# A change to a kernel

A Trainium2 kernel in Tile for eight cores. Each change is traced through the code before it is run; then its result is given, and at the end why.

## The inputs

From the reference program:

~~~python
D_MODEL = 2048
BATCH = 1
SEQ = 256
DEPTH = 1
N_MIXERS = 2
EPS = 1e-6
ML_HEADS = 8
ML_DQK = 128
ML_DV = 256
ML_CHUNK = 64
GATE_CAP = 15.0
SW_HEADS = 32
SW_KV_HEADS = 4
SW_HEAD_DIM = 64
SW_WINDOW = 128
SW_BLOCK = 128
D_FF = 5632
CONV_WIDTH = 3
kernel_name = "hybrid_mlstm_swa_convffn_adaln"
_drawn_inputs = setup_float32
def setup_float32(seed: int = 0) -> dict:
    key = jax.random.key(0)
    ks = jax.random.split(key, 24)
    D, F = D_MODEL, D_FF
    H = ML_HEADS
    ml_in = 2 * H * ML_DQK + 2 * H * ML_DV + 2 * H
    sw_in = (SW_HEADS + 2 * SW_KV_HEADS) * SW_HEAD_DIM
    def nrm(k, shape, scale):
        return jax.random.normal(k, shape, jnp.float32) * scale
    f_bias = jnp.linspace(3.0, 6.0, H, dtype=jnp.float32)
    gate_bias = jnp.concatenate([nrm(ks[4], (H,), 0.1), f_bias + nrm(ks[5], (H,), 0.1)])
    return {
        "x": nrm(ks[0], (BATCH, SEQ, D), 1.0),
        "c": nrm(ks[1], (BATCH, D), 1.0),
        "l0_w_mod": nrm(ks[2], (D, 6 * D), 0.5 * D ** -0.5),
        "l0_b_mod": nrm(ks[3], (6 * D,), 0.01),
        "l0_w_in": nrm(ks[6], (D, ml_in), D ** -0.5),
        "l0_gate_bias": gate_bias,
        "l0_h_norm": 1.0 + nrm(ks[7], (H * ML_DV,), 0.02),
        "l0_w_out": nrm(ks[8], (H * ML_DV, D), (H * ML_DV) ** -0.5),
        "l0_w_up": nrm(ks[9], (D, 2 * F), D ** -0.5),
        "l0_conv_w": nrm(ks[10], (CONV_WIDTH, 2 * F), CONV_WIDTH ** -0.5),
        "l0_conv_b": nrm(ks[11], (2 * F,), 0.01),
        "l0_w_down": nrm(ks[12], (F, D), F ** -0.5),
        "l1_w_mod": nrm(ks[13], (D, 6 * D), 0.5 * D ** -0.5),
        "l1_b_mod": nrm(ks[14], (6 * D,), 0.01),
        "l1_w_qkv": nrm(ks[15], (D, sw_in), D ** -0.5),
        "l1_q_norm": 1.0 + nrm(ks[16], (SW_HEAD_DIM,), 0.02),
        "l1_k_norm": 1.0 + nrm(ks[17], (SW_HEAD_DIM,), 0.02),
        "l1_sinks": nrm(ks[18], (SW_HEADS,), 1.0),
        "l1_w_out": nrm(ks[19], (SW_HEADS * SW_HEAD_DIM, D), (SW_HEADS * SW_HEAD_DIM) ** -0.5),
        "l1_w_up": nrm(ks[20], (D, 2 * F), D ** -0.5),
        "l1_conv_w": nrm(ks[21], (CONV_WIDTH, 2 * F), CONV_WIDTH ** -0.5),
        "l1_conv_b": nrm(ks[22], (2 * F,), 0.01),
        "l1_w_down": nrm(ks[23], (F, D), F ** -0.5),
    }
def setup_float32(seed=0):
    import zlib
    import numpy as np
    out = dict(_drawn_inputs(seed))
    spreads = {}
    factors = {'l0_b_mod': 4.938, 'l0_h_norm': 78.974, 'l0_conv_b': 87.613}
    for name, (base, spread) in spreads.items():
        noise = np.random.default_rng([zlib.crc32(name.encode()), seed]).standard_normal(out[name].shape)
        drawn = base * np.exp(spread * noise) if base else spread * noise
        out[name] = __import__('jax').numpy.asarray(drawn.astype(out[name].dtype))
    for name, factor in factors.items():
        out[name] = (out[name] * factor).astype(out[name].dtype)
    return out
def setup_inputs():
    return {k: jnp.asarray(v).astype(jnp.bfloat16) for k, v in setup_float32(0).items()}
~~~

## The kernel

This version passes the check below.

~~~python
import concourse.bass as bass
import concourse.tile as tile
from concourse import mybir
from concourse.masks import make_identity
BF = mybir.dt.bfloat16
F32 = mybir.dt.float32
ACT = mybir.ActivationFunctionType
ALU = mybir.AluOpType
D = 2048
S = 256
NH = 8
DK = 128
DV = 256
FF = 5632
FC = FF // 8
KT = D // 128
EPS = 1e-6
CAP = 15.0
GROUPS = [list(range(8))]
def input_shard_spec():
    return {}
def kernel(tc, ins, outs):
    nc = tc.nc
    with nc.allow_non_contiguous_dma(reason="per-core column slices"), nc.allow_low_precision(
        reason="bf16 operands"
    ):
        _body(tc, nc, ins, outs[0])
def _body(tc, nc, ins, out):
    x_d = ins["x"]
    w_mod = ins["l0_w_mod"]
    w_in = ins["l0_w_in"]
    w_out = ins["l0_w_out"]
    w_up = ins["l0_w_up"]
    w_down = ins["l0_w_down"]
    pe, act, dve, pool, sp = nc.tensor, nc.scalar, nc.vector, nc.gpsimd, nc.sync
    ET = mybir.EngineType
    with (
        tc.sbuf_pool(name="per", bufs=1) as per,
        tc.sbuf_pool(name="wk", bufs=2) as wk,
        tc.sbuf_pool(name="wmp", bufs=3) as wmp,
        tc.psum_pool(name="pm", bufs=5) as pm,
        tc.psum_pool(name="pt", bufs=3) as pt,
        tc.manual_schedule(engines={ET.PE, ET.Activation, ET.DVE, ET.Pool, ET.SP}),
    ):
        def P(shape, dt, name):
            return per.tile(shape, dt, name=name)
        ev0 = P([128, 8, 4], F32, "ev0")
        ev1 = [P([128, 8, 2, 128], BF, f"ev1_{h}") for h in range(2)]
        UC = [128, 129]
        NU = [2 * c + 2 for c in UC]
        ev2 = [P([128, 8, NU[h]], BF, f"ev2_{h}") for h in range(2)]
        evs = P([128, 8, 2], BF, "evs")
        PIECES = [(0, 0, 256), (1, 0, 192), (1, 192, 64)]
        ev3 = [P([128, 8, n], BF, f"ev3_{i}") for i, (_, _, n) in enumerate(PIECES)]
        ev4 = [P([128, 8, 256], BF, f"ev4_{t}") for t in range(2)]
        shared = [ev0, *ev1, *ev2, evs, *ev3, *ev4]
        history = []
        last = [4]
        def load(dst, src, depth=4):
            depth = last[0] = max(depth, last[0] - 1)
            i = sp.dma_start(out=dst, in_=src)
            if len(history) >= depth:
                tc.add_manual_dep(i.ins, history[-depth], mybir.DependencyInfo(
                    mybir.DependencyClass.Sync, mybir.DependencyReason.DATA), reason="bounded load queue")
            history.append(i.ins.name)
        c16 = P([16, 128], BF, "c16")
        act.dma_start(out=c16[:], in_=ins["c"][0, :].rearrange("(k p) -> k p", p=128))
        xr = per.tile([128, 2, D], BF, name="xr", tag="big8")
        def load_x(t):
            for h in range(2):
                load(xr[:, t, h * 1024:(h + 1) * 1024], x_d[0, t * 128:(t + 1) * 128, h * 1024:(h + 1) * 1024])
        load_x(0)
        load_x(1)
        pid = nc.partition_id(engines=[ET.SP, ET.Pool, ET.DVE])
        act.preload_act_table_set("natural_log_exp_and_others")
        wmod_v = w_mod.rearrange("(k p) (s n) -> p k s n", p=128, s=6)
        def load_mod(seg, step=4, depth=None):
            w = wmp.tile([128, KT, 256], BF, name=f"wm{seg}", tag="wm")
            k = 0
            while k < KT:
                n = KT - k if KT - k == 4 else step
                load(w[:, k:k + n, :], wmod_v[:, k:k + n, seg, bass.ds(pid * 256, 256)], depth or {4: 4, 2: 5}[step])
                k += n
            return w
        wsc1 = load_mod(1)
        wsh1 = load_mod(0)
        idb = P([128, 128], BF, "idb")
        make_identity(nc, idb[:])
        st = P([14, 128], BF, "st")
        pool.dma_start(out=st[0:12, :], in_=ins["l0_b_mod"].rearrange("(s n) -> s n", s=6)[:, bass.ds(pid * 256, 256)]
                       .rearrange("s (j p) -> s j p", p=128))
        pool.dma_start(out=st[12:14, :], in_=ins["l0_h_norm"][bass.ds(pid * 256, 256)].rearrange("(j p) -> j p", p=128))
        gb = P([128, 2], BF, "gb")
        pool.dma_start(out=gb[:], in_=ins["l0_gate_bias"].rearrange("(a h) -> a h", h=8)[:, bass.ds(pid, 1)]
                       .rearrange("a h -> (a h)").partition_broadcast(128))
        xs = P([128, 2, 256], BF, "xs")
        for t in range(2):
            pool.tensor_copy(xs[:, t, :], xr[:, t, bass.ds(pid * 256, 256)])
        epst = P([128, 1], F32, "epst")
        dve.memset(epst[:], EPS)
        idf = P([128, 128], F32, "idf")
        make_identity(nc, idf[:])
        maskT = P([128, 128], BF, "maskT")
        dve.memset(maskT[:], 0.0)
        pool.affine_select(out=maskT[:], in_=maskT[:], compare_op=ALU.is_ge, fill=-30000.0,
                           base=0, pattern=[[1, 128]], channel_multiplier=-1)
        tri = P([128, 128], F32, "tri")
        dve.memset(tri[:], 1.0)
        pool.affine_select(out=tri[:], in_=tri[:], compare_op=ALU.is_ge, fill=0.0,
                           base=0, pattern=[[1, 128]], channel_multiplier=-1)
        zer = P([128, 512], BF, "zer")
        dve.memset(zer[:], 0.0)
        win_v = w_in.rearrange("(k p) n -> p k n", p=128)
        NV = 272
        win = per.tile([128, KT * 784], BF, name="win", tag="win")
        wvg = win[:, 0:KT * NV].rearrange("p (k n) -> p k n", k=KT)
        wqk = win[:, KT * NV:KT * (NV + 256)].rearrange("p (k a n) -> p k a n", k=KT, a=2)
        wo = win[:, KT * (NV + 256):KT * 784].rearrange("p (k n) -> p k n", k=KT)
        load(wvg[:, :, 256:272], win_v[:, :, 6144:6160])
        for k in range(0, KT, 2):
            load(wvg[:, k:k + 2, 0:256], win_v[:, k:k + 2, bass.ds(2048 + pid * 256, 256)], 7)
        win_qk = win_v[:, :, 0:2048].rearrange("p k (a n) -> p k a n", a=2)
        for k in range(0, KT, 4):
            for a in range(2):
                load(wqk[:, k:k + 4, a, :], win_qk[:, k:k + 4, a, bass.ds(pid * 128, 128)])
        for k in range(0, KT, 4):
            load(wo[:, k:k + 4, :], win_v[:, k:k + 4, bass.ds(4096 + pid * 256, 256)])
        wout = P([128, KT, 256], BF, "wout")
        wout_v = w_out.rearrange("(k p) n -> p k n", p=128)
        for k, n in ((0, 3), (3, 3), (6, 3), (9, 3), (12, 4)):
            load(wout[:, k:k + n, :], wout_v[:, k:k + n, bass.ds(pid * 256, 256)], 5)
        wmg1 = load_mod(2, 2)
        wsc2 = load_mod(4, 4, 9)
        wu = P([128, KT, 2, FC], BF, "wu")
        wup_v = w_up.rearrange("(k p) (a n) -> p k a n", p=128, a=2)
        for k in range(0, KT, 2):
            for a in range(2):
                load(wu[:, k:k + 2, a, 0:256], wup_v[:, k:k + 2, a, bass.ds(pid * FC, 256)], 5)
        wsh2 = load_mod(3)
        for a in range(2):
            for k in range(0, KT, 2):
                load(wu[:, k:k + 2, a, 256:FC], wup_v[:, k:k + 2, a, bass.ds(pid * FC + 256, FC - 256)])
        wd = per.tile([128, 6, D], BF, name="wd", tag="win")
        wmg2 = load_mod(5)
        for k in range(6):
            lo = 64 if k == 5 else 0
            for h in range(1 if lo else 2):
                w = D if lo else D // 2
                load(wd[lo:128, k, h * w:(h + 1) * w],
                     w_down[bass.ds(pid * FC + k * 128, 128 - lo), h * w:(h + 1) * w])
        v1 = P([128, 2, 256], BF, "v1")
        aT = P([128, 6, S], BF, "aT")
        onesb = P([128, 1], BF, "onesb")
        onesf = P([128, 128], F32, "onesf")
        negf = P([1, 128], BF, "negf")
        with tc.collective(replica_groups=GROUPS, shared_outs=[b[:] for b in shared], sems=14) as cc:
            sems = list(cc.sems)
            def exchange(dst, src, pattern, rearrange=False):
                sem = sems.pop(0)
                kw = dict(rearrange=pattern) if rearrange else dict(repeat=pattern)
                cc.remote_dma_broadcast_einops(dst, src, remote_sem=sem, **kw)
                cc.wait_inc(sem, 16, acquire=[dst])
            pc = pt.tile([128, 16], BF, name="pc", tag="t")
            pe.transpose(pc[:], c16[:], idb[0:16, 0:16])
            ce = wk.tile([128, 16], F32, name="ce")
            act.activation(ce[:], pc[:], ACT.Exp, scale=-1.0)
            dve.tensor_scalar(ce[:], ce[:], 1.0, None, ALU.add)
            dve.reciprocal(ce[:], ce[:])
            sc = P([128, 16], BF, "sc")
            scf = P([128, 16], F32, "scf")
            dve.tensor_tensor(scf[:], ce[:], pc[:], ALU.mult)
            dve.tensor_copy(sc[:], scf[:])
            dve.memset(onesf[:], 1.0)
            dve.memset(onesb[:], 1.0)
            dve.memset(negf[:], -1.0)
            dve.memset(aT[0:64, 5, :], 0.0)
            xnT = P([128, KT, S], BF, "xnT")
            def warm(n):
                pw = pt.tile([128, 512], F32, name="pw", tag="t")
                for _ in range(n):
                    pe.matmul(pw[:], idb[:], zer[:], start=True, stop=True)
            def gemv_start(w):
                ps = [pt.tile([128, 1], F32, name="pg", tag="t") for _ in range(2)]
                for g in range(4):
                    gemv_part(ps, w, g)
                return ps
            def gemv_part(ps, w, g):
                for j in range(2):
                    for k in range(4 * g, 4 * g + 4):
                        pe.matmul(ps[j][:], w[:, k, j * 128:(j + 1) * 128], sc[:, k:k + 1], start=k == 0, stop=k == KT - 1)
            def gemv_end(ps, dst, seg):
                for j in range(2):
                    b = cols[:, seg * 2 + j:seg * 2 + j + 1]
                    if j:
                        act.activation(dst[:, j:j + 1], ps[j][:], ACT.Identity, bias=b)
                    else:
                        dve.tensor_scalar(dst[:, j:j + 1], ps[j][:], b, None, ALU.add)
            def gemv(w, dst, seg):
                gemv_end(gemv_start(w), dst, seg)
            def squares(t):
                ss = wk.tile([128, 2], F32, name="ss")
                for h in range(2):
                    junk = wk.tile([128, D // 2], BF, name="junk", bufs=1)
                    act.activation(junk[:], xr[:, t, h * 1024:(h + 1) * 1024], ACT.Square, accum_out=ss[:, h:h + 1])
                return ss
            def root(ss):
                s1 = wk.tile([128, 1], F32, name="s1")
                dve.tensor_tensor(s1[:], ss[:, 0:1], ss[:, 1:2], ALU.add)
                act.activation(s1[:], s1[:], ACT.Ln, scale=1.0 / D, bias=epst[:])
                act.activation(s1[:], s1[:], ACT.Exp, scale=-0.5)
                return s1
            def normalise(t, h, s1):
                dve.tensor_scalar(xr[:, t, h * 512:(h + 1) * 512], xr[:, t, h * 512:(h + 1) * 512], s1[:], None, ALU.mult)
            def trans(t, k):
                px = pt.tile([128, 4, 128], BF, name="px", tag="t")
                for i in range(4):
                    pe.transpose(px[:, i, :], xr[:, t, (k + i) * 128:(k + i + 1) * 128], idb[:])
                return px
            def evac_x(t, g, px, eng=dve):
                dst = xnT[:, 4 * g:4 * g + 4, t * 128:(t + 1) * 128]
                if eng is act:
                    act.activation(dst, px[:], ACT.Copy)
                else:
                    dve.tensor_copy(dst, px[:])
            cols = P([128, 14], F32, "cols")
            pst = pt.tile([128, 14], BF, name="pst", tag="t")
            warm(6)
            pe.transpose(pst[:], st[:], idb[0:14, 0:14])
            s1 = root(squares(0))
            dve.tensor_copy(cols[:], pst[:])
            dve.tensor_scalar(cols[:, 2:4], cols[:, 2:4], 1.0, None, ALU.add)
            dve.tensor_scalar(cols[:, 8:10], cols[:, 8:10], 1.0, None, ALU.add)
            ss1 = squares(1)
            for g in range(4):
                normalise(0, g, s1)
            pxs0 = []
            for g in range(4):
                pxs0.append(trans(0, 4 * g))
                if g == 2:
                    s1 = root(ss1)
                if g > 0:
                    evac_x(0, g - 1, pxs0[g - 1])
            for g in range(4):
                normalise(1, g, s1)
                if g == 0:
                    evac_x(0, 3, pxs0[3])
            mine0 = P([128, 4], F32, "mine0")
            pg0 = gemv_start(wsc1)
            pg1 = [pm.tile([128, 1], F32, name="pg", tag="m") for _ in range(2)]
            for g in range(4):
                evac_x(1, g, trans(1, 4 * g), act if g in (1, 3) else dve)
                if g == 0:
                    gemv_end(pg0, mine0[:, 2:4], 1)
                if g < 3:
                    gemv_part(pg1, wsh1, g)
            gemv_part(pg1, wsh1, 3)
            gemv_end(pg1, mine0[:, 0:2], 0)
            warm(6)
            exchange(ev0[:], mine0[:], "R p f -> S p R f")
            ccol = P([44, 128], BF, "ccol")
            pool.memset(ccol[:], 0.0)
            for j in range(4):
                src = (ins["l0_conv_w"][j] if j < 3 else ins["l0_conv_b"]).rearrange("(a f) -> a f", a=2)
                r0 = j * 11
                pool.dma_start(out=ccol[r0:r0 + 10, :], in_=src[:, bass.ds(pid * FC, 640)].rearrange("a (t p) -> a t p", p=128))
                pool.dma_start(out=ccol[r0 + 10:r0 + 11, :], in_=src[:, bass.ds(pid * FC + 640, 64)])
            hmT = xnT
            def modulate(eng, dst, src, k):
                r, j = k // 2, k % 2
                if eng is act:
                    act.activation(dst, src, ACT.Identity, scale=ev0[:, r, 2 + j:3 + j], bias=ev0[:, r, j:j + 1])
                else:
                    eng.tensor_scalar(dst, src, ev0[:, r, 2 + j:3 + j], ev0[:, r, j:j + 1], ALU.mult, ALU.add)
            pv = [pm.tile([128, NV], F32, name=f"pv{t}", tag="m") for t in range(2)]
            for k in range(KT):
                modulate(act if k % 3 == 2 else dve, hmT[:, k, :], xnT[:, k, :], k)
                for t in range(2):
                    pe.matmul(pv[t][:], hmT[:, k, t * 128:(t + 1) * 128], wvg[:, k, :], start=k == 0, stop=k == KT - 1)
            gq = P([128, 2, 2], F32, "gq")
            for t in range(2):
                dve.tensor_tensor(gq[:, t, :], pv[t][:, 256:272].rearrange("p (a h) -> p a h", a=2)[:, :, bass.ds(pid, 1)]
                                  .rearrange("p a h -> p (a h)"), gb[:], ALU.add)
            pq = [pm.tile([128, S], F32, name=f"pq{a}", tag="m") for a in range(2)]
            def qk_proj(u0, u1):
                for u in range(u0, u1):
                    for a in range(2):
                        for k in range(2 * u, 2 * u + 2):
                            pe.matmul(pq[a][:], wqk[:, k, a, :], hmT[:, k, :], start=k == 0, stop=k == KT - 1)
            qk_proj(0, 4)
            gf = gq[:].rearrange("p t c -> p (t c)")
            ge = P([128, 4], F32, "ge")
            act.activation(ge[:], gf, ACT.Exp, scale=-2.0 / CAP)
            dve.tensor_scalar(ge[:], ge[:], 1.0, None, ALU.add)
            dve.reciprocal(ge[:], ge[:])
            gc = P([128, 2, 2], F32, "gc")
            dve.tensor_scalar(gc[:].rearrange("p t c -> p (t c)"), ge[:], 2 * CAP, -CAP, ALU.mult, ALU.add)
            ef = P([128, 2], F32, "ef")
            act.activation(ef[:], gc[:, :, 1], ACT.Exp, scale=-1.0)
            nlf = P([128, 2], F32, "nlf")
            act.activation(nlf[:], ef[:], ACT.Ln, bias=1.0)
            for t in range(2):
                act.activation(v1[:, t, :], pv[t][:, 0:256], ACT.Copy)
            pcs = pt.tile([128, 2], F32, name="pcs", tag="t")
            pe.matmul(pcs[:, 0:1], tri[:], nlf[:, 0:1], start=True, stop=True)
            pe.matmul(pcs[:, 1:2], tri[:], nlf[:, 1:2], start=True, stop=False)
            pe.matmul(pcs[:, 1:2], onesf[:], nlf[:, 0:1], start=False, stop=True)
            acol = P([128, 2], F32, "acol")
            dve.tensor_tensor(acol[:], pcs[:], gc[:, :, 0], ALU.add)
            nF = P([128, 2], F32, "nF")
            dve.tensor_copy(nF[:], pcs[:])
            qk_proj(4, 5)
            par = pt.tile([1, 256], F32, name="par", tag="t")
            for t in range(2):
                pe.transpose(par[:, t * 128:(t + 1) * 128], acol[:, t:t + 1], idf[:])
            mrow = P([1, 256], BF, "mrow")
            dve.tensor_tensor_scan(out=mrow[:], data0=zer[0:1, 0:256], data1=par[:], initial=0.0, op0=ALU.max, op1=ALU.max)
            qk_proj(5, 7)
            dms = {}
            for t, s in ((0, 0), (1, 0), (1, 1)):
                pdm = pt.tile([128, 128], F32, name="pdm", tag="t")
                if s == t:
                    pe.matmul(pdm[:], idb[:], maskT[:], start=True, stop=False)
                pe.matmul(pdm[:], negf[:], mrow[:, t * 128:(t + 1) * 128], start=s != t, stop=True)
                dm = P([128, 128], F32, f"dm{t}{s}")
                act.activation(dm[:], pdm[:], ACT.Exp, bias=acol[:, s:s + 1])
                dms[t, s] = dm
            pcl = pt.tile([128, 2, 2], BF, name="pcl", tag="t")
            for t in range(2):
                pe.transpose(pcl[:, t, 0:1], mrow[:, t * 128:(t + 1) * 128], idb[0:1, 0:1])
            em = P([128, 2], F32, "em")
            dve.tensor_tensor(em[:], nF[:], pcl[:, :, 0], ALU.subtract)
            act.activation(em[:], em[:], ACT.Exp)
            qk_proj(7, 8)
            qT = P([128, S], BF, "qT")
            kT = P([128, S], BF, "kT")
            act.activation(qT[:], pq[0][:], ACT.Copy)
            dve.tensor_scalar(kT[:], pq[1][:], DK ** -0.5, None, ALU.mult)
            ccols = P([128, 44], F32, "ccols")
            pcc = pt.tile([128, 44], BF, name="pcc", tag="t")
            pe.transpose(pcc[:], ccol[:], idb[0:44, 0:44])
            dve.tensor_copy(ccols[:], pcc[:])
            wsum = P([128, 11], F32, "wsum")
            dve.tensor_tensor(wsum[:], ccols[:, 0:11], ccols[:, 11:22], ALU.add)
            wneg = P([128, 11, 2], F32, "wneg")
            dve.tensor_scalar(wneg[:, :, 0], wsum[:], -1.0, None, ALU.mult)
            dve.tensor_scalar(wneg[:, :, 1], ccols[:, 0:11], -1.0, None, ALU.mult)
            dve.tensor_tensor(wsum[:], wsum[:], ccols[:, 22:33], ALU.add)
            po = [pm.tile([128, 2, 128], F32, name="po", tag="m")]
            def o_proj(t, u0, u1):
                for u in range(u0, u1):
                    j, k = u // KT, u % KT
                    pe.matmul(po[t][:, j, :], wo[:, k, j * 128:(j + 1) * 128], hmT[:, k, t * 128:(t + 1) * 128],
                              start=k == 0, stop=k == KT - 1)
            o_proj(0, 0, 10)
            ptl = {}
            for t, s in ((0, 0), (1, 0), (1, 1)):
                psc = pt.tile([128, 128], F32, name="psc", tag="t")
                pe.matmul(psc[:], kT[:, s * 128:(s + 1) * 128], qT[:, t * 128:(t + 1) * 128], start=True, stop=True)
                w = P([128, 128], BF, f"ptl{t}{s}")
                dve.tensor_tensor(w[:], dms[t, s][:], psc[:], ALU.mult)
                ptl[t, s] = w
            o_proj(0, 10, 24)
            pn = [pm.tile([128, 256], F32, name=f"pn{t}", tag="m") for t in range(2)]
            pden = pt.tile([128, 2], F32, name="pden", tag="t")
            ssq = P([128, 2], F32, "ssq")
            for t in range(2):
                for s in range(t + 1):
                    pe.matmul(pden[:, t:t + 1], ptl[t, s][:], onesb[:], start=s == 0, stop=s == t)
            for t in range(2):
                for s in range(t + 1):
                    pe.matmul(pn[t][:], ptl[t, s][:], v1[:, s, :], start=s == 0, stop=s == t)
            o_proj(0, 24, 32)
            rd = P([128, 2], F32, "rd")
            dve.scalar_tensor_tensor(rd[:], pden[:], -1.0, em[:], ALU.mult, ALU.max)
            dve.tensor_tensor(rd[:], rd[:], pden[:], ALU.max)
            dve.scalar_tensor_tensor(rd[:], rd[:], EPS, rd[:], ALU.mult, ALU.mult)
            msq = P([128, 2], F32, "msq")
            def head_norm(t):
                jk = wk.tile([128, 256], BF, name="jk")
                act.activation(jk[:], pn[t][:], ACT.Square, accum_out=ssq[:, t:t + 1])
                act.activation(msq[:, t:t + 1], ssq[:, t:t + 1], ACT.Ln, scale=1.0 / DV, bias=rd[:, t:t + 1])
                act.activation(msq[:, t:t + 1], msq[:, t:t + 1], ACT.Exp, scale=-0.5)
                og = wk.tile([128, 256], BF, name="og")
                dve.tensor_scalar(og[:], pn[t][:], msq[:, t:t + 1], None, ALU.mult)
                return og
            def turn(og):
                pog = pt.tile([128, 2, 128], BF, name="pog", tag="t")
                for j in range(2):
                    pe.transpose(pog[:, j, :], og[:, j * 128:(j + 1) * 128], idb[:])
                w = wk.tile([128, 2, 128], BF, name="ogT")
                for j in range(2):
                    dve.tensor_scalar(w[:, j, :], pog[:, j, :], cols[:, 12 + j:13 + j], None, ALU.mult)
                return w
            def gate(t):
                eo = wk.tile([128, 2, 128], F32, name="eo")
                act.activation(eo[:], po[t][:], ACT.Exp, scale=-1.0)
                act.activation(eo[:], eo[:], ACT.Ln, bias=1.0)
                sg = wk.tile([128, 2, 128], BF, name="sgo")
                act.activation(sg[:], eo[:], ACT.Exp, scale=-1.0)
                return sg
            def send_o(t, ogT, sg):
                o1 = P([128, 2, 128], BF, f"o1_{t}")
                dve.tensor_tensor(o1[:], ogT[:], sg[:], ALU.mult)
                exchange(ev1[t][:], o1[:], "R p j f -> S p R j f")
            xsT = P([128, 2, S], BF, "xsT")
            pxs = pt.tile([128, 2, S], BF, name="pxs", tag="t")
            for j in range(2):
                for t in range(2):
                    pe.transpose(pxs[:, j, t * 128:(t + 1) * 128], xs[:, t, j * 128:(j + 1) * 128], idb[:])
            po.append(pm.tile([128, 2, 128], F32, name="po", tag="m"))
            og0 = head_norm(0)
            sg0 = gate(0)
            o_proj(1, 0, 6)
            ogT0 = turn(og0)
            send_o(0, ogT0, sg0)
            og1 = head_norm(1)
            dve.tensor_copy(xsT[:], pxs[:])
            o_proj(1, 6, 22)
            ogT1 = turn(og1)
            o_proj(1, 22, 32)
            sg1 = gate(1)
            send_o(1, ogT1, sg1)
            def cw(tap, ft):
                return ccols[:, tap * 11 + ft:tap * 11 + ft + 1]
            g1 = P([128, 2], F32, "g1")
            sc2 = P([128, 2], F32, "sc2")
            x1T = [P([128, 2, 128], F32, f"x1T{t}") for t in range(2)]
            hf = [P([128, NU[t]], BF, f"hf{t}") for t in range(2)]
            x1 = [P([128, 256], F32, f"x1_{t}") for t in range(2)]
            py = []
            def w_out_proj(t, j):
                if j == 0:
                    py.append(pm.tile([128, 2, 128], F32, name="py", tag="m"))
                for k in range(KT):
                    pe.matmul(py[t][:, j, :], wout[:, k, j * 128:(j + 1) * 128], ev1[t][:, k // 2, k % 2, :],
                              start=k == 0, stop=k == KT - 1)
            def residual_sum(t):
                u = UC[t]
                sq = wk.tile([128, 2, 128], BF, name="sq")
                prs = pt.tile([128, 1], F32, name="prs", tag="t")
                for j in range(2):
                    dve.scalar_tensor_tensor(x1T[t][:, j, :], py[t][:, j, :], g1[:, j:j + 1],
                                             xsT[:, j, t * 128:(t + 1) * 128], ALU.mult, ALU.add)
                    act.activation(sq[:, j, :], x1T[t][:, j, :], ACT.Square)
                sqs[t] = (sq, prs)
            sqs = {}
            def square_sum(t):
                u = UC[t]
                sq, prs = sqs[t]
                for j in range(2):
                    pe.matmul(prs[:], sq[:, j, :], onesb[:], start=j == 0, stop=j == 1)
                dve.tensor_copy(hf[t][:, 2 * u:2 * u + 1], prs[:])
                dve.tensor_tensor(hf[t][:, 2 * u + 1:2 * u + 2], prs[:], hf[t][:, 2 * u:2 * u + 1], ALU.subtract)
            def send_hf(t):
                u = UC[t]
                if t:
                    dve.memset(hf[1][:, 0:258].rearrange("p (j n) -> p j n", j=2)[:, :, 128:129], 0.0)
                for j in range(2):
                    dve.tensor_scalar(hf[t][:, j * u:j * u + 128], x1T[t][:, j, :], sc2[:, j:j + 1], None, ALU.mult)
                exchange(ev2[t][:], hf[t][:], "R p f -> S p R f")
            def residual(t):
                pxx = pt.tile([128, 256], F32, name="pxx", tag="t")
                for j in range(2):
                    pe.transpose(pxx[:, j * 128:(j + 1) * 128], x1T[t][:, j, :], idf[:])
                act.activation(x1[t][:], pxx[:], ACT.Copy)
            rb = [P([128, 128], F32, f"rb{t}") for t in range(2)]
            def rstd(t):
                u = UC[t]
                tot = wk.tile([128, 1], F32, name="tot")
                dve.reduce_sum(tot[:], ev2[t][:, :, 2 * u:2 * u + 2], axis=mybir.AxisListType.XY)
                if t == 0:
                    act.activation(tot[:], tot[:], ACT.Ln, scale=1.0 / D, bias=epst[:])
                    act.activation(tot[:], tot[:], ACT.Exp, scale=-0.5)
                    y = tot
                else:
                    I32 = mybir.dt.int32
                    v = wk.tile([128, 1], F32, name="nv")
                    dve.tensor_scalar(v[:], tot[:], 1.0 / D, EPS, ALU.mult, ALU.add)
                    y = wk.tile([128, 1], F32, name="ny")
                    sh = wk.tile([128, 1], I32, name="nsh")
                    dve.tensor_scalar(sh[:], v[:].bitcast(I32), 1, None, ALU.logical_shift_right)
                    dve.tensor_scalar(y[:].bitcast(I32), sh[:], -1, 0x5F3759DF, ALU.mult, ALU.add)
                    w = wk.tile([128, 1], F32, name="nw")
                    for _ in range(2):
                        dve.tensor_tensor(w[:], y[:], y[:], ALU.mult)
                        dve.tensor_scalar(w[:], w[:], v[:], -0.5, ALU.mult, ALU.mult)
                        dve.scalar_tensor_tensor(y[:], w[:], 1.5, y[:], ALU.add, ALU.mult)
                dg = wk.tile([128, 128], F32, name="dg")
                dve.tensor_scalar(dg[:], idf[:], y[:], None, ALU.mult)
                return dg
            def spread(t, dg):
                prb = pt.tile([128, 128], F32, name="prb", tag="t")
                pe.matmul(prb[:], onesf[:], dg[:], start=True, stop=True)
                act.activation(rb[t][:], prb[:], ACT.Copy)
            gemv(wmg1, g1[:], 2)
            warm(3)
            w_out_proj(0, 0)
            w_out_proj(0, 1)
            residual_sum(0)
            gemv(wsc2, sc2[:], 4)
            square_sum(0)
            send_hf(0)
            residual(0)
            w_out_proj(1, 0)
            w_out_proj(1, 1)
            residual_sum(1)
            wux = P([128, KT, 2, 64], BF, "wux")
            zz = [P([128, 2 + S], BF, f"zz{ft}") for ft in range(11)]
            for ft in range(11):
                pool.memset(zz[ft][:, 0:2], 0.0)
            bs = P([128, 11], F32, "bs")
            s2 = P([128, 11], F32, "s2")
            pus = {}
            gates = {}
            acs = {}
            FA = [0, 5, 1, 6]
            pool.memset(wd[0:64, 5, :], 0.0)
            def mm_up(t, ft, k):
                u = UC[t] if ft not in FA else 128
                v = UC[t]
                if ft < 10:
                    a, i = ft // 5, ft % 5
                    w = wu[:, k, a, i * 128:(i + 1) * 128]
                else:
                    w = wux[:, k].rearrange("p a n -> p (a n)")
                pe.matmul(pus[t, ft][:], w, ev2[t][:, k // 2, (k % 2) * v:(k % 2) * v + u], start=k == 0, stop=k == KT - 1)
            def new_up(t, ft):
                pus[t, ft] = pm.tile([128, UC[t] if ft not in FA else 128], F32, name="pu", tag="m")
            def evac(t, ft):
                pu, z = pus[t, ft], zz[ft]
                dve.tensor_tensor(z[:, 2 + t * 128:130 + t * 128], pu[:, 0:128], rb[t][:], ALU.mult)
                if t == 1:
                    ac = wk.tile([128, S], F32, name="ac", bufs=8)
                    acs[ft] = ac
                    if ft in FA:
                        act.activation(ac[:], z[:, 2:258], ACT.Copy, scale=cw(2, ft))
                    else:
                        sh = pu[:, 128:129]
                        act.activation(bs[:, ft:ft + 1], sh, ACT.Identity, scale=wsum[:, ft:ft + 1], bias=cw(3, ft))
                        act.activation(z[:, 0:2], sh.to_broadcast([128, 2]), ACT.Copy, scale=-1.0)
                        act.activation(ac[:], z[:, 2:258], ACT.Identity, scale=cw(2, ft), bias=bs[:, ft:ft + 1])
            def offset(ft, sh):
                act.activation(s2[:, ft:ft + 1], sh, ACT.Copy)
                act.activation(bs[:, ft:ft + 1], s2[:, ft:ft + 1], ACT.Identity, scale=wsum[:, ft:ft + 1], bias=cw(3, ft))
                dve.scalar_tensor_tensor(acs[ft][:, 0:2], wneg[:, ft, :], s2[:, ft:ft + 1], acs[ft][:, 0:2], ALU.mult, ALU.add)
            def tap(ft, i):
                z, ac = zz[ft], acs[ft]
                dve.scalar_tensor_tensor(ac[:], z[:, i:i + S], cw(i, ft), ac[:], ALU.mult, ALU.add)
            def gate_of(ft):
                b = bs[:, ft:ft + 1] if ft in FA else 0.0
                r = slice(64, 128) if ft == 10 else slice(0, 128)
                sg = P([128, S], BF, f"sg{ft}")
                act.activation(sg[r, :], acs[ft][0:r.stop - r.start, :], ACT.Silu, bias=b)
                gates[ft] = sg
            def product(ft):
                ac = acs[ft]
                if ft in FA:
                    dve.scalar_tensor_tensor(aT[:, ft - 5, :], ac[:], bs[:, ft:ft + 1], gates[ft - 5][:], ALU.add, ALU.mult)
                elif ft < 10:
                    dve.tensor_tensor(aT[:, ft - 5, :], gates[ft - 5][:], ac[:], ALU.mult)
                else:
                    dve.tensor_tensor(aT[64:128, 5, :], gates[10][64:128, :], ac[64:128, :], ALU.mult)
            convs = []
            products = []
            def finish_conv(between=lambda: None):
                ft = convs.pop(0) if convs else None
                if ft is not None:
                    tap(ft, 1)
                between()
                if ft is not None:
                    tap(ft, 0)
                    if ft not in FA and (ft < 5 or ft == 10):
                        gate_of(ft)
                while products:
                    product(products.pop(0))
                if ft is not None and ft not in FA and ft >= 5:
                    products.append(ft)
            def send_sh2():
                mine_s = P([128, 2], BF, "mine_s")
                gemv(wsh2, mine_s, 3)
                exchange(evs[:], mine_s[:], "R p f -> S p R f")
            def late_offsets():
                ps = pm.tile([128, len(FA)], F32, name="ps", tag="m")
                for i, ft in enumerate(FA):
                    a, c = ft // 5, ft % 5
                    for k in range(KT):
                        pe.matmul(ps[:, i:i + 1], wu[:, k, a, c * 128:(c + 1) * 128], evs[:, k // 2, k % 2:k % 2 + 1],
                                  start=k == 0, stop=k == KT - 1)
                return ps
            g2 = P([128, 2], F32, "g2")
            g2p = P([128, 2, 2], BF, "g2p")
            g2b = P([128, 256], F32, "g2b")
            def g2_gemv():
                gemv(wmg2, g2, 5)
                dve.tensor_copy(g2p[:, 0, :], g2[:])
                dve.tensor_tensor(g2p[:, 1, :], g2[:], g2p[:, 0, :], ALU.subtract)
            def g2_spread():
                pgb = pt.tile([128, 256], F32, name="pgb", tag="t")
                for j in range(2):
                    for i in range(2):
                        pe.matmul(pgb[:, j * 128:(j + 1) * 128], g2p[:, i, j:j + 1].to_broadcast([128, 128]), idb[:],
                                  start=i == 0, stop=i == 1)
                dve.tensor_copy(g2b[:], pgb[:])
            def extra(eng, a, k0, k1):
                for k in range(k0, k1, 4):
                    eng.tensor_copy(wux[:, k:k + 4, a], wu[:, k:k + 4, a, 640:704])
            def group(t, fts, hooks={}):
                for ft in fts:
                    new_up(t, ft)
                for k in range(KT):
                    for ft in fts:
                        mm_up(t, ft, k)
                    if k in hooks:
                        hooks[k]()
                for ft in fts:
                    evac(t, ft)
            def second_half(fts):
                for ft in fts:
                    new_up(1, ft)
                    for k in range(KT):
                        mm_up(1, ft, k)
                    if dgs:
                        if ft == fts[0]:
                            continue
                        spread(1, dgs.pop())
                        evac(1, fts[0])
                        convs.append(fts[0])
                    finish_conv(lambda: evac(1, ft))
                    convs.append(ft)
            dgs = []
            def hook1():
                square_sum(1)
                send_hf(1)
                dgs.append(rstd(0))
            def hook7():
                spread(0, dgs.pop())
                act.preload_act_table_set("silu_and_others")
            def hook13():
                dgs.append(rstd(1))
                residual(1)
            group(0, FA, {1: hook1, 7: hook7, 13: hook13})
            second_half(FA[:2])
            send_sh2()
            second_half(FA[2:])
            dve.tensor_copy(ev2[1][:, :, 0:258].rearrange("p r (j n) -> p r j n", j=2)[:, :, :, 128], evs[:])
            finish_conv()
            def hook_offsets():
                ps = late_offsets()
                for i, ft in enumerate(FA):
                    offset(ft, ps[:, i:i + 1])
                    if ft < 5:
                        gate_of(ft)
            group(0, [2, 3, 4], {4: hook_offsets})
            products.extend([5, 6])
            second_half([2, 3, 4])
            extra(dve, 0, 0, 16)
            group(0, [7, 8, 9])
            extra(dve, 1, 0, 16)
            second_half([7, 8, 9])
            group(0, [10])
            second_half([10])
            finish_conv()
            finish_conv()
            part_ = per.tile([128, 2 * D], BF, name="part", tag="big8")
            part, o = [], 0
            for _, _, n in PIECES:
                part.append(part_[:, o:o + 8 * n].rearrange("p (s c) -> p s c", s=8))
                o += 8 * n
            KD = [0, 1, 2, 3, 4, 5]
            def down_bank(t, b, ks, pd):
                for k in ks:
                    rhs = wd[:, k, :].rearrange("p (s c) -> p s c", s=8)[:, :, b * 64:(b + 1) * 64]
                    pe.matmul(pd[:].rearrange("p (s c) -> p s c", s=8), aT[:, k, t * 128:(t + 1) * 128], rhs,
                              start=k == KD[0], stop=k == KD[-1])
            def down_out(t, b, pd, eng):
                i = 0 if t == 0 else 1 + b // 3
                dst = part[i][:, :, b * 64 - PIECES[i][1]:b * 64 - PIECES[i][1] + 64]
                src = pd[:].rearrange("p (s c) -> p s c", s=8)
                if eng is act:
                    act.activation(dst, src, ACT.Copy)
                else:
                    dve.tensor_copy(dst, src)
            def send_part(i):
                exchange(ev3[i][:], part[i], "R p S f -> S p R f", rearrange=True)
            def final_sum(i):
                n = PIECES[i][2]
                if i == 0:
                    f = wk.tile([128, n], F32, name="f0", bufs=1)
                    dve.reduce_sum(f[:], ev3[0][:].rearrange("p r f -> p f r"), axis=mybir.AxisListType.X)
                else:
                    f = pt.tile([128, n], F32, name="pf", tag="t")
                    for r in range(8):
                        pe.matmul(f[:], idb[:], ev3[i][:, r, :], start=r == 0, stop=r == 7)
                return f
            def final_part(i):
                t, c, n = PIECES[i]
                f = final_sum(i)
                f1 = wk.tile([128, 256], F32, name="f1")
                dve.tensor_tensor(f1[:, 0:n], f[:], g2b[:, c:c + n], ALU.mult)
                fin = P([128, n], BF, f"fin{i}")
                dve.tensor_tensor(fin[:], f1[:, 0:n], x1[t][:, c:c + n], ALU.add)
                return fin
            def final(i, fin):
                t, c, n = PIECES[i]
                exchange(ev4[t][:, :, c:c + n], fin[:], "R p f -> S p R f")
                if c + n == 256:
                    with tc.If(pid == 0):
                        sp.dma_start(out=out[0, t * 128:(t + 1) * 128, :], in_=ev4[t][:].rearrange("p r f -> p (r f)"))
            banks = [pm.tile([128, 512], F32, name="pd", tag="m") for _ in range(4)]
            for k in KD:
                if k == KD[-1]:
                    g2_gemv()
                for b in range(4):
                    down_bank(0, b, [k], banks[b])
            for b in range(4):
                down_out(0, b, banks[b], act if b % 2 else dve)
            send_part(0)
            for b in range(4):
                pd = pm.tile([128, 512], F32, name="pd", tag="m")
                down_bank(1, b, KD, pd)
                if b < 3:
                    down_out(1, b, pd, act)
                    if b == 0:
                        g2_spread()
                    if b == 1:
                        f0 = final_part(0)
                    if b == 2:
                        send_part(1)
                else:
                    down_out(1, b, pd, act)
                    send_part(2)
            final(0, f0)
            final(1, final_part(1))
            final(2, final_part(2))
~~~

## The check

Each version is built for the chip and then run in the instruction-level simulator with its race detector on. The run must end, and the outputs must be finite and agree with the reference within bounds. A version can fail by a data race, a semaphore race, a deadlock, NaN or inf, wrong values, a read of memory that it has not written, or a refusal by the build. The simulator fills memory that was never written with NaN and refuses most reads of bytes that still belong to an earlier tile. Tile gives a tile its slot at its first write; tiles of one tag take their slots in the order in which the code first writes them, while other ready work may be reordered; a deadlock over slots is found when the kernel is built.

## Change 1, to the kernel above

~~~diff
--- before.py
+++ after.py
@@ -1,6 +1,7 @@
 import concourse.bass as bass
 import concourse.tile as tile
 from concourse import mybir
+from concourse.libnrt import PhysicalAddress, get_dma_mask_from_physical, logical_to_physical_core_id
 from concourse.masks import make_identity
 BF = mybir.dt.bfloat16
 F32 = mybir.dt.float32
@@ -160,6 +161,19 @@
                 kw = dict(rearrange=pattern) if rearrange else dict(repeat=pattern)
                 cc.remote_dma_broadcast_einops(dst, src, remote_sem=sem, **kw)
                 cc.wait_inc(sem, 16, acquire=[dst])
+            def point_to_point(target, dst, src, engines):
+                sem = sems.pop(0)
+                for arm in tc.SwitchCoreId([ET.Pool], n=512):
+                    rank = arm.logical % 8
+                    to = logical_to_physical_core_id(arm.logical - rank + target(rank), arm.node_id_4, trn_type="TRN2")
+                    mask, n = 0, 0
+                    for e in range(16):
+                        if n < engines and get_dma_mask_from_physical(arm.pa.phys, to) >> e & 1:
+                            mask, n = mask | 1 << e, n + 1
+                    assert n == engines
+                    pa = PhysicalAddress.from_phys(to, node_id=arm.node_id_4)
+                    cc.remote_dma(dst(rank), src(rank), remote_sem=sem, pid=pa.pnc, routing_id=pa.rid, dma_engine_mask=mask)
+                return sem
             pc = pt.tile([128, 16], BF, name="pc", tag="t")
             pe.transpose(pc[:], c16[:], idb[0:16, 0:16])
             ce = wk.tile([128, 16], F32, name="ce")
@@ -702,7 +716,8 @@
                 return fin
             def final(i, fin):
                 t, c, n = PIECES[i]
-                exchange(ev4[t][:, :, c:c + n], fin[:], "R p f -> S p R f")
+                sem = point_to_point(lambda rank: 0, lambda rank: ev4[t][:, rank, c:c + n], lambda rank: fin[:], 8)
+                cc.wait_inc(sem, 64, acquire=[ev4[t][:, :, c:c + n]])
                 if c + n == 256:
                     with tc.If(pid == 0):
                         sp.dma_start(out=out[0, t * 128:(t + 1) * 128, :], in_=ev4[t][:].rearrange("p r f -> p (r f)"))
~~~

### Trace

1. The hunks, in order.
 - Import: adds `PhysicalAddress`, `get_dma_mask_from_physical` and `logical_to_physical_core_id`.
 - New helper `point_to_point(target, dst, src, engines)`: pops one semaphore, opens a Pool switch over core ids (`n=512`), and in each arm issues one `cc.remote_dma` with an engine mask and a routing address.
 - `final`: the broadcast of `fin` into `ev4[t][:, :, c:c+n]` becomes a send to rank 0's `ev4[t][:, rank, c:c+n]` on 8 engines, followed by `cc.wait_inc(sem, 64, acquire=[...])`. The `tc.If(pid == 0)` store is unchanged. No pool tag, PSUM bank or tile size changes.

2. Are there enough semaphores? The pops are ev0 (1), ev1 (2), ev2 (2), evs (1), ev3 (3) and the final pieces (3), which makes 12 against `sems=14`. Each final piece still takes its own semaphore, so no two transfers share a count. This closes at `sem = sems.pop(0)`.

3. Shapes. For piece 0, t=0, c=0, n=256: the source `fin[:]` is [128, 256] BF and the destination `ev4[0][:, rank, 0:256]` is [128, 256] BF. For piece 1, t=1, c=0, n=192: [128, 192] to `ev4[1][:, rank, 0:192]`. For piece 2, t=1, c=192, n=64: [128, 64] to `ev4[1][:, rank, 192:256]`. Dim 0 is the 128 partitions and each row is one contiguous run. Both ends are SBUF, which DMA can reach. The shapes agree.

4. Do eight writers collide on rank 0? Rank 0 writes slot 0, rank 3 writes slot 3, rank 7 writes slot 7, each n columns wide. Pieces 1 and 2 share a tile but take columns 0:192 and 192:256. Every byte of rank 0's `ev4[0]` and `ev4[1]` is named once. Nothing wrote those bytes earlier in the kernel, and `ev4` stays in `shared_outs`. No write-write overlap exists.

5. Does the target arithmetic reach rank 0 of the same group? With `rank = arm.logical % 8`, the destination is `arm.logical - rank + 0`. For logical 0 that is 0, for logical 5 it is 0, for logical 15 it is 8. In the group `list(range(8))` all eight cores therefore address logical core 0, one of them being core 0 itself. The address becomes `pa.pnc` and `pa.rid`. The bodies of the library functions are left out, so their return values cannot be checked.

6. Can the mask loop trip its assertion? `n < engines and mask >> e & 1` groups as a test of bit e, and `mask | 1 << e` sets it. The loop keeps the first 8 allowed engines and `assert n == engines` demands 8. A route with fewer than 8 permitted engines would stop the build. The value of `get_dma_mask_from_physical` is not printed, and the Trainium skill does not say how many bits it sets. This stays an unproved risk.

7. Does 64 match what arrives at rank 0? The Trainium skill's DMA page describes completion as one strongly ordered +1 from each participating engine after that engine's data. The broadcast constant of 16 agrees if 16 engines are split over 8 destinations: 2 engines per destination times 8 senders gives 16. The new count is 8 engines times 8 senders, which gives 64. Waiting for the full 64 means all eight slots have landed on rank 0; at 63, one engine's share may still be outstanding. On rank 0 the constant is right.

8. Is the store on rank 0 ordered? For t=0 it reads `ev4[0][:]`, acquired by piece 0's wait. For t=1 it reads all of `ev4[1]`, acquired by piece 1's wait on columns 0:192 and piece 2's on 192:256. Each acquire names exactly the columns its semaphore covers, so on rank 0 the read follows the data.

9. What reaches the semaphore on ranks 1 to 7? Before the change, `exchange` sent to every rank, so each rank's copy of the semaphore rose to 16. Now each arm sends to `target(rank)`, and the call passes `lambda rank: 0`. The remote increment travels with the transfer to rank 0. Rank 1's semaphore for piece 0 receives 0 increments; rank 4's, 0; rank 7's, 0. Pieces 1 and 2 behave alike.

10. Do those ranks skip the wait? The line `cc.wait_inc(sem, 64, acquire=[ev4[t][:, :, c:c + n]])` stands at the top level of `final`, before `if c + n == 256` and before `with tc.If(pid == 0)`. The `if` is a Python test, equal on all cores. The printed program therefore asks every core to wait for 64. For piece 1 no conditional block follows at all.

11. Could the wait fall only on the consumer? The only reader of `ev4` is `sp.dma_start` inside the `If`. If the builder attached the wait solely to that instruction within the conditional body, ranks 1 to 7 would branch around it and finish. The body of `wait_inc` is left out. No printed line places the wait inside the conditional, and a wait ahead of the block, or one executed by an engine as written, stays at 0 of 64 for ever on seven cores.

12. Neighbours on Pool. Before `final(0, f0)` come the ev3 sends, whose counts are unchanged. `fin` is complete before the switch, since the tile is written by DVE in `final_part` and tracked as a read of each arm. No removed wait protects another buffer: the former receive into `ev4` on ranks 1 to 7 had no reader there, and nothing reuses those bytes. Unwritten `ev4` on those ranks is never read, because the store is confined to `pid == 0`, so no NaN can leak.

13. Weighing. Data, shapes, slots and count are consistent on rank 0. The mask assertion is possible but unproved. The wait for 64 on ranks 1 to 7, where no sender supplies an increment, follows from the printed lines and does not depend on timing. The expectation is that rank 0 completes while the other cores stall at the first final wait and the run does not end; the remaining doubt is whether the wait is carried only by the guarded store.

Verdict before the run: it deadlocks (chance of passing: 38 in 100).

### Result

The version deadlocked.

~~~text
concourse.bass_interp.DeadlockException: Deadlock detected!
 Core 2 deadlocked waiting for Sem97 (barrier_Pool_Activation_PE_DVE_SP_release), sem=0 is_ge 1 in instruction I-6489
 Core 2 deadlocked waiting for Sem97 (barrier_Pool_Activation_PE_DVE_SP_release), sem=0 is_ge 1 in instruction I-6491
~~~

## Trying a fix

Step 9 found it: Core 2 gains none of the 64 announced. The announcement executes nothing; the kernel's end waits for it, so Sem97, the barrier's release, likely stays 0 there. The repair must announce all three counts on rank 0 alone, inside the storing `tc.If`.

~~~diff
--- before.py
+++ after.py
@@ -715,10 +715,14 @@
                 dve.tensor_tensor(fin[:], f1[:, 0:n], x1[t][:, c:c + n], ALU.add)
                 return fin
+            arrivals = []
             def final(i, fin):
                 t, c, n = PIECES[i]
                 sem = point_to_point(lambda rank: 0, lambda rank: ev4[t][:, rank, c:c + n], lambda rank: fin[:], 8)
-                cc.wait_inc(sem, 64, acquire=[ev4[t][:, :, c:c + n]])
+                arrivals.append((sem, ev4[t][:, :, c:c + n]))
                 if c + n == 256:
                     with tc.If(pid == 0):
+                        while arrivals:
+                            s, dst = arrivals.pop(0)
+                            cc.wait_inc(s, 64, acquire=[dst])
                         sp.dma_start(out=out[0, t * 128:(t + 1) * 128, :], in_=ev4[t][:].rearrange("p r f -> p (r f)"))
             banks = [pm.tile([128, 512], F32, name="pd", tag="m") for _ in range(4)]
~~~

Rank 0 announces 64 on one semaphore before its first store and on two before its second, so each store waits for all its columns. On ranks 1 to 7 the join pads the counts, so the wait at the end can finish. The risks are whether an `If` without an `Else` pads the untaken path, and whether 8 engines from 8 senders really give 64. Both seem likely to hold. Chance of passing: 77 in 100.

The patched version passed the check.

The run settles both doubts of the forecast: the `If` without an `Else` ends cleanly, and 64 is reached on rank 0. The patch cures the fault and gives up nothing: the point-to-point sends stay, with no added order among them. "must announce ... inside the storing `tc.If`" is too strict: rank 0's arm of the switch could likely carry the announcement too, untried. The patched version was not run on a chip.

## Why change 1 failed

The deciding rule comes from the tools' source: by default `wait_inc` only declares a count, but at the end of a Tile kernel every announced count is waited for, read or not. Arms may announce different totals, and the join pads the others up to the largest. Before the change, the `exchange` broadcast raised every rank's semaphore to 16, which made an unconditional announcement legal.

A chip would hang too, since no sender ever raises those semaphores; the Trainium skill's page on hangs lists unsatisfiable semaphore waits among the usual causes.

The trace in hindsight. Steps 9 and 10 decided it. Step 11's escape, by which those ranks "would branch around it and finish", fails: the store is indeed the only reader that waits, but the kernel's end waits as well. Step 13's "stall at the first final wait" is false, since `wait_inc` executes nothing by default and holds no engine. Nor does the wait on ranks 1 to 7 follow "from the printed lines", as step 13 says: it needs the rule about the kernel's end.

Step 2's "no two transfers share a count" holds only between pieces: the eight senders of one piece share one count on rank 0, as step 7 reckons. The recounts hold: 12 semaphores of 14, 2 × 8 = 16, 8 × 8 = 64. Steps 5, 6 and 11 rested on left-out library or builder code. The result settles step 6's doubt: the build got past `assert n == engines`, and the patched version keeps that helper. The deadlock also settles step 13's remaining doubt, whether the wait is carried only by the guarded store: it is not.

To carry over. When a change alters which ranks receive a transfer, or how much each send adds, check on every core whether each announced count can still be met. Every count that a core announces must be met by the kernel's end, even where nothing reads the buffer; one announced only in the receiver's branch is padded on the other cores.
